# A change to a kernel

A Trainium2 kernel in raw Bass. Each change is traced through the code before it is run; then its result is given, and at the end why.

## The inputs

From the reference program:

~~~python
D_MODEL = 2048
BATCH = 1
SEQ = 256
DEPTH = 1
HEAD_DIM = 128
SB_HEADS = 8
DSA_HEADS = 8
IDX_HEADS = 16
IDX_DIM = 64
TOPK_MAX = 256
D_FF = 5632
CONV_WIDTH = 3
Q_BLOCK = 128
ROPE_THETA = 10000.0
NORM_EPS = 1e-6
N_MOD = 6
SB_WIDTH = SB_HEADS * HEAD_DIM
DSA_WIDTH = DSA_HEADS * HEAD_DIM
IDX_Q_WIDTH = IDX_HEADS * IDX_DIM
IN_SPLIT_SIZES = (SB_WIDTH, SB_WIDTH, SB_WIDTH, DSA_WIDTH, DSA_WIDTH, DSA_WIDTH,
                  IDX_Q_WIDTH, IDX_DIM, IDX_HEADS, D_MODEL, D_MODEL)
IN_WIDTH = 3 * SB_WIDTH + 3 * DSA_WIDTH + IDX_Q_WIDTH + IDX_DIM + IDX_HEADS + 2 * D_MODEL
N_META = 16
CONV_W = D_MODEL // 2
N_CONV_GROUPS = 16
CONV_K = 3
RWKV_W = D_MODEL // 2
HEAD_N = 64
N_RWKV_HEADS = RWKV_W // HEAD_N
DECAY_LORA = 96
AAA_LORA = 96
GATE_LORA = 256
FFN_K = 3
RMS_EPS = 1e-6
GN_EPS = 64e-5
DECAY_SCALE = math.exp(-0.5)
CONV_COLS = 3 * CONV_W
RWKV_COLS = 3 * RWKV_W + DECAY_LORA + AAA_LORA + GATE_LORA
IN_COLS = CONV_COLS + RWKV_COLS
def setup_inputs(seed=0):
    out = dict(first_inputs(seed))
    for name, value in second_inputs(seed + 1).items():
        if name != "x":
            out[name + "_2"] = value
    return out
def setup_inputs(seed=0):
    import zlib
    import numpy as np
    out = dict(_drawn_inputs(seed))
    spreads = {}
    factors = {'conv_b': 4.674,
     'w_decay_up_2': 8.0,
     'a_up_2': 3.4,
     'k_k_2': 8.0,
     'ln_x_w_2': 2.995,
     'ln_x_b_2': 7.735}
    for name, (base, spread) in spreads.items():
        noise = np.random.default_rng([zlib.crc32(name.encode()), seed]).standard_normal(out[name].shape)
        drawn = base * np.exp(spread * noise) if base else spread * noise
        out[name] = jnp.asarray(drawn.astype(out[name].dtype))
    for name, factor in factors.items():
        out[name] = (out[name] * factor).astype(out[name].dtype)
    return out
~~~

## The kernel

This version passes the check below. Parts that the changes do not touch are left out, as marked.

~~~python
import math
from contextlib import ExitStack
import numpy as np
import concourse.bass as bass
from concourse import mybir
F32 = mybir.dt.float32
F32R = mybir.dt.float32r
I32 = mybir.dt.int32
ACT = mybir.ActivationFunctionType
ALU = mybir.AluOpType
AX = mybir.AxisListType.X
P = 128
D = 2048
WORK = 18432
KD = D // P
T = 256
META = 16
NT = META + T
# ... lines 19 to 26 left out
SLOT = KH * UNIT
NSLOT = 4
LATE = 512
# ... lines 30 to 54 left out
KW = W // P
# ... lines 56 to 86 left out
    if phase in CROSSED and first(i) and u < 4:
# ... lines 88 to 90 left out
    return 2 if phase in CROSSED and first(i) and s == 0 else 2 * s + 1
# ... lines 92 to 98 left out
    count, before = [0] * NSLOT, {}
    for name, iters, units, slots, dmas in STREAM:
        before[name] = list(count)
# ... lines 102 to 105 left out
    count, before = 0, {}
    for name, iters, units, _, _ in STREAM:
        before[name] = count
# ... lines 109 to 152 left out
def build(nc, A, out):
    before, unit0 = landed_before(), units_before()
    with ExitStack() as ctx:
# ... lines 156 to 164 left out
        bank = ctx.enter_context(nc.psum_tensor("bank", [P, 8, 512], F32))
        ring = sb("ring", [P, NSLOT, SLOT])
        whi_at = cursor[0]
        whi = sb("whi", [P, 2, SLOT], F32R)
        wlo = sb("wlo", [P, 2, SLOT], F32R)
        res = sb("res", [P, KD, NT])
        hx_at = cursor[0]
        hx = sb("hx", [P, KD, 2, NT], F32R)
        hhi, hlo = hx[:, :, 0, :], hx[:, :, 1, :]
        hT = sb("hraw", [P, KD, 2, NT], at=hx_at)[:, :, 1, :]
# ... lines 175 to 182 left out
        consts = sb("consts", [P, cwidth])
# ... lines 184 to 191 left out
        rms = sb("rms", [P, NT], at=xs_at + 4 * 4 * NT)
# ... lines 193 to 206 left out
        work = sb("work", [P, WORK])
# ... lines 208 to 219 left out
        def carve(*shapes, of=None):
            at, views, whole = 0, [], work if of is None else of
# ... lines 222 to 236 left out
        def weights(slot, k, n):
            return ring[:, slot, 0:k * n].rearrange("p (k n) -> p k n", k=k)
        def parts(u, k, n):
            return tuple(w[:, u % 2, 0:k * n].rearrange("p (k n) -> p k n", k=k) for w in (whi, wlo))
        params_in, consts_in = sem("params_in"), sem("consts_in")
        x_loaded = sem("x_loaded")
        landed = [sem(f"landed{s}") for s in range(NSLOT)]
        hi_done, lo_done, used = sem("hi_done"), sem("lo_done"), sem("used")
        x_hi, x_lo = sem("x_hi"), sem("x_lo")
        tile_done = sem("tile_done")
        h_scaled, h_hi, h_lo, h_meta = sem("h_scaled"), sem("h_hi"), sem("h_lo"), sem("h_meta")
        y_hi, y_lo = sem("y_hi"), sem("y_lo")
        ada_used = sem("ada_used")
        late_landed = [sem(f"late_landed{n}") for n in range(NSLOT)]
# ... lines 251 to 253 left out
        rms_ready, gated, gates_spilled, gates_landed = (
            sem(n) for n in ("rms_ready", "gated", "gates_spilled", "gates_landed"))
# ... lines 256 to 259 left out
        squared, summed, rooted = (sem(n) for n in ("squared", "summed", "rooted"))
# ... lines 261 to 272 left out
        c_landed, c_ready = sem("c_landed"), sem("c_ready")
# ... lines 274 to 297 left out
        def multiplied(eng, phase, u, i):
            eng.wait_ge(used, twice(phase, u, i) + 2)
        def twice(phase, u, i):
            return i * (2 * PLAN[phase][2]) + 2 * (unit0[phase] + u)
        def half_of(t, u, h, n):
            return t[:, u % 2, h * SLOT // 2:(h * SLOT + n) // 2]
        def round_half(phase, u, i, h, n=SLOT):
            if h == 0:
                arrived(nc.scalar, phase, u, i)
# ... lines 307 to 320 stand in the diff
        def is_split(pe, phase, u, h, i):
            pe.wait_ge(lo_done, twice(phase, u, i) + (h + 1))
        KI_N = KH * 144
        def first_half_read(eng, phase):
            eng.wait_ge(used, twice(phase, PLAN[phase][2] - 1, PLAN[phase][1] - 1) + 1)
        def all_read(eng, phase):
            multiplied(eng, phase, PLAN[phase][2] - 1, PLAN[phase][1] - 1)
# ... lines 328 to 341 left out
        def round_x(phase, u, i, srcs):
            if isinstance(i, int) and i == 0 and u < 2:
                pass
            else:
                nc.scalar.wait_ge(used, twice(phase, u, i) - 2)
# ... lines 347 to 352 left out
        def rest_x(phase, u, i, srcs):
            nc.vector.wait_ge(x_hi, x_number(phase, u, i) + 1)
            at = 0
            for src in srcs:
                n = src.shape[-1]
                last = nc.vector.tensor_tensor(xlo[:, u % 2, at:at + n], src, xhi[:, u % 2, at:at + n].bitcast(F32), ALU.subtract)
                at += n
            last.then_inc(x_lo, 1)
        def threefold(out_ap, a, b, start, stop):
            kw = dict(skip_group_check=True)
            nc.tensor.matmul(out_ap, a[0], b[0], start=start, stop=False, **kw)
            nc.tensor.matmul(out_ap, a[0], b[1], start=False, stop=False, **kw)
            return nc.tensor.matmul(out_ap, a[1], b[0], start=False, stop=stop, **kw)
        def twofold(b, a, x, start, stop):
            kw = dict(skip_group_check=True)
# ... lines 368 to 378 left out
        mergedT = work[:, 4 * KW * T:6 * KW * T].rearrange("p (k t) -> p k t", k=KD)
# ... lines 380 to 382 left out
        kiT = lowT[:, 12, :]
        relu = lowT[:, 13:16, :].rearrange("p a t -> p (a t)")
        posf = lowT[:, 12, :]
        posi = lowT[:, 13, :].bitcast(I32)
        small = small[:, 0, :]
        c_all = work[:, 6 * KW * T - 5 * LATE:6 * KW * T - 5 * LATE + D]
# ... lines 389 to 394 stand in the diff
        wo_ring = work[:, 0:NSLOT * LATE].rearrange("p (a n) -> p a n", a=NSLOT)
        past, seen = const("past"), const("seen")
        assert UP_END <= WORK - 3 * LATE
        gates_at = 2 * 8 * T + KD * T + 2 * KD * T
        gates = work[:, gates_at:gates_at + 2 * T].rearrange("p (a t) -> p a t", a=2)
        assert gates_at + 4 * T <= WORK - 2 * LATE
        ropeA, ropeB = work[:, gates_at:gates_at + 2 * T], work[:, gates_at + 2 * T:gates_at + 4 * T]
# ... lines 402 to 416 left out
        tiles = work[:, 0:7 * KW * NT].rearrange("p (k t) -> p k t", k=7 * KW)
# ... lines 418 to 425 left out
        raM, bM, kM, vM = carve((8, 2, C), (8, C), (8, C), (8, C), of=ring[:, 0:2, :].rearrange("p a n -> p (a n)"))
        NMs = (NM0, NM1)
        NL_meta, TT_meta, G_meta = carve((8, P), (8, C), (8, C), of=ring[:, 2, :])
        NM_meta, = carve((8, C), of=ring[:, 3, :])
# ... lines 430 to 439 left out
        spare_const = consts[:, cw["past"][0]:cw["seen"][1]]
        per_token, per_token2 = spare_const[:, 0:NT], spare_const[:, NT:2 * NT]
        zt = bs
        halves_of_p = [slice(0, C), slice(C, P)]
# ... lines 444 to 458 left out
        def pairs_of(at, g):
            return slice(at + 2 * (g - 1), at + 2 * g)
# ... lines 461 to 472 left out
        def phase_end(eng, n, meet=True, stands_for=1):
            eng.drain().then_inc(phase_done, stands_for)
            if meet:
                eng.wait_ge(phase_done, 3 * n)
        @block.sync
        def _(sp):
# ... lines 479 to 506 stand in the diff
                    return lo_done, twice(name, u, i) + 2
                def body(i):
                    for u in range(per):
                        if first(i) and u < slots:
                            if free[u] is not None:
                                sp.wait_ge(*free[u])
                        else:
                            sp.wait_ge(*read(u - slots, i))
                        for dst, src in units(u, i):
                            sp.dma_start(dst, src).then_inc(landed[u % slots], 16)
                repeat(sp, count, body)
                for s in range(slots):
                    free[s] = read(per - slots + s, count - 1)
# ... lines 520 to 537 left out
            phase("sb", halves_of("sb", A["w_in"], lambda s: SB_OFF + s * W, UNIT))
            wv = feature_major(A["w_in"])
            def ki_units(u, i):
                w144, k = weights(u, KH, 144), slice(u * KH, (u + 1) * KH)
# ... lines 542 to 545 left out
            phase("qi", halves_of("qi", A["w_in"], lambda s: QI_OFF + s * UNIT, 0))
            phase("dsa", halves_of("dsa", A["w_in"], lambda s: DSA_OFF + s * W, UNIT))
            def merge_units(u, i):
                if u >= 2:
                    return half_unit(A["w_oab"], u, u, i * UNIT)
                return half_unit(A["w_in"], u, u, i * UNIT + (GATE_OFF + D))
            phase("merge", merge_units)
            phase("wo", row_units(A["w_oab"]))
            def up_units(name, w):
                return halves_of(name, w, lambda s: (s % 2) * F + (s // 2) * UNIT, 2 * UNIT)
            phase("up", up_units("up", A["w_up"]))
            phase("down", row_units(A["w_down"]))
            w2 = A["w_in_2"]
            phase("rkv", halves_of("rkv", w2, lambda s: RW_OFF + s * UNIT, W))
            def lora_units(u, i):
                k = slice((u % 2) * KH, (u % 2 + 1) * KH)
# ... lines 562 to 565 left out
            sp.wait_ge(*free[3])
            sp.dma_start(ring[0:LORA, 3, 0:W], A["w_decay_up_2"]).then_inc(lora_landed, 16)
            sp.dma_start(ring[0:LORA, 3, W:2 * W], A["a_up_2"]).then_inc(lora_landed, 16)
            phase("conv2", halves_of("conv2", w2, lambda s: s * W, UNIT))
            sp.wait_ge(loraup_tiles, 2 * KW)
            sp.wait_ge(w1_done, 1)
            sp.dma_start(weights(3, 2, W), feature_major(A["g_up_2"])).then_inc(lora_landed, 16)
            free[3] = (gate_tiles, KW)
            free[0] = free[1] = (tok_done, 4)
            free[2] = (y_done, 1)
            def mix_units(u, i):
                v = feature_major(A["w_out_2"])[:, 2 * u:2 * u + 2, :]
                return [(weights(u % NSLOT, 2, W), v[:, :, i * W:(i + 1) * W])]
            phase("mix2", mix_units)
            phase("up2", up_units("up2", A["w_gate_up_2"]))
            phase("down2", row_units(A["w_down_2"]))
            multiplied(sp, "up2", PLAN["up2"][2] - 1, PLAN["up2"][1] - 1)
            sp.dma_start(g_rows[:], A["g_rows"]).then_inc(params_in, 16)
            for b in range(8):
                t, q = b // 4, b % 4
                sp.wait_ge(tile_done, TOLD["result"] + b + 1)
                sp.dma_start(out[:, t, q * 512:(q + 1) * 512], weighed[:, b, :]).then_inc(stored, 16)
            sp.wait_ge(stored, 8 * 16)
        norms = {"act": 0, "pe": 0, "dve": 0}
# ... lines 590 to 593 left out
        def row_made(eng, b):
            if b in (5, 7):
                eng.wait_ge(used, twice("down2", PLAN["down2"][2] - 1, PLAN["down2"][1] - 1) + (b - 3) // 2)
            else:
                eng.wait_ge(f_done, 6 * (KF - 1) + (1, 2, 3, 4, 5, None, 6)[b])
        def square_tiles(n, ks, src, ready=None):
            for k in ks:
                if ready:
                    ready(k)
                squares_made["act"] += 1
                nc.scalar.activation(sq[:, k, 0:n], src(k), ACT.Square).then_inc(squared, 1)
        def load_root_table():
            n = norms["act"]
            nc.scalar.activation(root_table[:, n:n + 1], epsc[:, 0:1], ACT.Sqrt)
        def norm_root(act, n):
            norms["act"] += 1
            act.wait_ge(summed, norms["act"])
            nc.scalar.activation(rms[:, 0:n], bank[:, 0, 0:n], ACT.Sqrt, scale=1.0 / D, bias=epsc[:, 0:1]).then_inc(rooted, 1)
        def norm_pe(pe, n, free=None, free_squares=1, added=False):
            if free:
                pe.wait_ge(*free)
            made = squares_made["pe"]
            squares_made["pe"] += KD
            ks = [0] + list(range(KD // 2, KD)) if added else list(range(KD))
            for k in ks:
# ... lines 619 to 624 left out
        def root_of_groups(act, n, norm):
            width, _ = token_groups(n)
            norms["act"] += 1
            act.wait_ge(summed, 2 * norm)
            nc.scalar.activation(rms[:, 0:width], bank[:, 0, 0:width], ACT.Sqrt, scale=1.0 / D, bias=epsc[:, 0:1]).then_inc(rooted, 1)
        def sums_by_group(pe, n, free, free_squares=1, added=False):
            width, starts = token_groups(n)
            pe.wait_ge(*free)
            made = squares_made["pe"]
            squares_made["pe"] += KD
            ks = [0] + list(range(KD // 2, KD)) if added else list(range(KD))
            for k in ks:
                pe.wait_ge(squared, made + max(KD // 2 + 1 if added else free_squares, k + 1))
                for g, at in enumerate(starts):
                    last = nc.tensor.matmul(bank[32 * g:32 * g + 32, 0, 0:width], ones[:, 0:32], sq[:, k, at:at + width],
                                            start=k == 0, stop=k == KD - 1, skip_group_check=True)
            last.then_inc(summed, 1)
        def spread_groups(pe, n, norm):
            width, starts = token_groups(n)
            pe.wait_ge(rms_ready, norm + 1)
            for g, at in enumerate(starts):
                last = nc.tensor.matmul(bank[:, 7, at:at + width], const("ident")[:, 32 * g:32 * g + 1].to_broadcast([P, P]), rms[:, 0:width],
                                        start=True, stop=True, skip_group_check=True)
            last.then_inc(summed, 1)
        def inverse_of_groups(dve, n):
            width, _ = token_groups(n)
            norms["dve"] += 1
            dve.wait_ge(rooted, norms["dve"])
            nc.vector.reciprocal(rms[:, 0:width], rms[:, 0:width]).then_inc(rms_ready, 1)
        handed = {"act": 0, "dve": 0}
        def hand_act(n, shift=None, before_last=None, beside={}):
            m = handed["act"]
            handed["act"] += 1
            for k in range(KD):
# ... lines 659 to 663 left out
                if shift is None:
                    ins = nc.scalar.activation(hhi[:, k, 0:n], hT[:, k, 0:n], ACT.Copy)
                else:
                    ins = nc.scalar.activation(hhi[:, k, 0:n], hT[:, k, 0:n], ACT.Identity, bias=shift[:, k:k + 1])
                ins.then_inc(h_hi, 1)
        def hand_scaled(src, g, n, k):
            nc.vector.scalar_tensor_tensor(hT[:, k, 0:n], src[:, k, :], g[:, k:k + 1], bank[:, 7, 0:n], ALU.mult, ALU.mult)\
                .then_inc(h_scaled, 1)
        def hand_rest(n, shift, k):
            nc.vector.wait_ge(h_hi, KD * handed["dve"] + k + 1)
            nc.vector.scalar_tensor_tensor(hlo[:, k, 0:n], hT[:, k, 0:n], shift[:, k:k + 1],
                                           hhi[:, k, 0:n].bitcast(F32), ALU.add, ALU.subtract).then_inc(h_lo, 1)
        x1 = res[:, :, META:NT]
        h1 = (hhi[:, :, 0:T], hlo[:, :, 0:T])
        hx1 = hx[:, :, :, 0:T]
        @block.tensor
        def _(pe):
# ... lines 681 to 683 left out
            def keep_warm(b, count):
                for _ in range(count):
                    nc.tensor.matmul(bank[:, b, 0:T], ones[:], consts[:, 0:T], start=True, stop=True)
            def tile_handed(k):
                pe.wait_ge(h_lo, KD * (handed_on[0] - 1) + k + 1)
            def hand_over(quarter):
# ... lines 690 to 703 stand in the diff
            def halves(quarter, k=KH):
                return range(quarter % 2 * (k // 2), (quarter % 2 + 1) * (k // 2))
            def project(phase, n, i, token_major, dst, between=None):
                for quarter in range(4):
                    half = quarter // 2
                    if first(i) and n == 0 and quarter == 0 and phase == "sb":
                        pe.wait_ge(gated, 1)
                    is_split(pe, phase, 2 * n + half, quarter % 2, i)
                    w = parts(half, KH, UNIT)
                    for t in range(2):
                        tt = slice(t * P, (t + 1) * P)
                        for k in halves(quarter):
                            kk_ = half * KH + k
                            to, start, stop = bank[:, dst, t * T:(t + 1) * T], kk_ == 0 and t == 0, half == 1 and k == KH - 1
                            if token_major:
                                a, b = [x[:, kk_, tt] for x in h1], [x[:, k, :] for x in w]
                            else:
                                a, b = [x[:, k, tt] for x in w], [x[:, kk_, :] for x in h1]
                            last = threefold(to, a, b, start, stop)
                    last.then_inc(used, 1)
# ... lines 724 to 765 left out
            for quarter in range(4):
                half = quarter // 2
                is_split(pe, "ki", half, quarter % 2, 0)
                w = [half_of(x, half, quarter % 2, KI_N).rearrange("p (k n) -> p k n", k=KH // 2) for x in (whi, wlo)]
                tiles_in = [(k, quarter * (KH // 2) + k) for k in range(KH // 2)]
                for k, kk_ in tiles_in:
                    threefold(bank[:, 0, 0:T], [x[:, k, 0:P] for x in w], [x[:, kk_, :] for x in h1], kk_ == 0, kk_ == KD - 1)
                for k, kk_ in tiles_in:
                    last = threefold(bank[0:IDX_HEADS, 0, T:2 * T], [x[:, k, P:144] for x in w], [x[:, kk_, :] for x in h1],
                                     False, kk_ == KD - 1)
                last.then_inc(used, 1)
# ... lines 777 to 790 left out
            for s in range(4):
                pe.wait_ge(*qi_free[s])
                for quarter in range(4):
# ... lines 794 to 801 left out
                    last.then_inc(used, 1)
# ... lines 803 to 852 left out
            def merge(i):
# ... lines 854 to 857 left out
                for quarter in range(4):
# ... lines 859 to 866 left out
                    last.then_inc(used, 1)
# ... lines 868 to 871 left out
                for s, b in enumerate((OUT_A, OUT_B)):
# ... lines 873 to 875 left out
                    for h in range(2):
# ... lines 877 to 884 left out
                        last.then_inc(used, 1)
            repeat(pe, 8, merge)
            phase_end(pe, 6, meet=False, stands_for=4)
            def quarter_of_pair(phase, s, u, quarter, i, rhs, width, free, wide=False):
# ... lines 889 to 913 left out
                last.then_inc(used, 1)
# ... lines 915 to 919 left out
            def token_sums(n):
                pe.wait_ge(tok_squared, KD * n)
                cols = slice(0 if n == 1 else MIX_AT, NT)
                for k in range(KD):
                    part = slice(k % 4 * 32, k % 4 * 32 + 32)
                    last = nc.tensor.matmul(bank[part, 6, cols], ones[:, 0:32], tok_squares[:, k, cols], start=k < 4, stop=k >= KD - 4,
                                            skip_group_check=True)
# ... lines 927 to 974 left out
            def by_rows_to_tokens(phase, bank_free):
                _, count, per, _, _ = PLAN[phase]
                def body(i):
                    for u in range(per):
                        pe.wait_ge(x_lo, x_number(phase, u, i) + 1)
                        for t in range(2):
                            a = [xs[:, u % 2, n, t * P:(t + 1) * P] for n in range(2)]
                            for q in range(4):
# ... lines 983 to 988 left out
                                last.then_inc(used if t == 1 and q % 2 else f_done, 1)
                repeat(pe, count, body)
            def by_rows(phase, bank_free):
                _, count, per, _, _ = PLAN[phase]
                def body(i):
                    for u in range(per):
                        pe.wait_ge(x_lo, x_number(phase, u, i) + 1)
                        b = [xs[:, u % 2, n, 0:T] for n in range(2)]
                        for h in range(2):
# ... lines 998 to 1004 left out
                            last.then_inc(used, 1)
# ... lines 1006 to 1019 left out
            linear("up", lambda s: (hx1, T, True), free=lambda i, q: pe.wait_ge(joined, i * 8 + (q - 7)))
# ... lines 1021 to 1315 left out
            gup = ring[:, 3, 0:2 * W].rearrange("p (k n) -> p k n", k=2)
# ... lines 1317 to 1358 left out
            def mix(i):
                for u in range(8):
                    pe.wait_ge(x_lo, x_number("mix2", u, i) + 1)
                    w = parts(u, 2, W)
                    for k in range(2):
                        is_split(pe, "mix2", u, k, i)
                        for m in range(KW):
# ... lines 1366 to 1370 left out
                            last = threefold(bank[:, m, 0:NMIX], [x[:, k, m * P:(m + 1) * P] for x in w],
                                             [x[:, u % 2, k * NMIX:(k + 1) * NMIX] for x in (xhi, xlo)], u == 0 and k == 0,
                                             u == 7 and k == 1)
                        last.then_inc(used, 1)
# ... lines 1375 to 1387 left out
                if b // 2 % 2 == 0:
                    pe.wait_ge(gate_scaled, 40 + b // 4 * 2 + b % 2 + 1)
                else:
                    pe.wait_ge(joined, UP_TILES + 40 + b // 4 * 2 + b % 2 + 1)
            by_rows_to_tokens("down2", pair_read)
            phase_end(pe, 22, meet=False)
            phase_end(pe, 23)
# ... lines 1395 to 1407 stand in the diff
            def modulation(k):
                act.wait_ge(ada_used, 2 * k + 2)
                nc.scalar.activation(mod[:, 0, k:k + 1], mod[:, 0, k:k + 1], ACT.Identity, bias=param("b_ada", k))
                step(nc.scalar.activation(gain[:, 0, k:k + 1], mod[:, 1, k:k + 1], ACT.Identity, scale=param("g_mix", k),
                                          bias=mod[:, 2, k:k + 1]))
# ... lines 1413 to 1419 stand in the diff
                        nc.scalar.activation(c_chunk[n], c_all[:, n * LATE:(n + 1) * LATE], ACT.Copy).then_inc(c_ready, 1)
# ... lines 1421 to 1427 stand in the diff
            round_unit("sb", 0, 0)
            for q in range(2):
                act.wait_ge(used, twice("ga", KD - 1, 0) + q + 1)
                nc.scalar.activation(gate_a[:, q * KW:(q + 1) * KW, :].rearrange("p a t -> p (a t)"),
                                     bank[:, 4 * q:4 * q + 4, :].rearrange("p b t -> p (b t)"), ACT.Sigmoid).then_inc(gated, 1)
                if q == 0:
                    round_unit("sb", 1, 0)
# ... lines 1435 to 1456 left out
            def sb(i, last):
                if not first(i):
                    step.begin(i - 1, 2)
                round_unit("sb", 2, i)
                round_unit("sb", 3, i)
# ... lines 1462 to 1470 left out
                round_unit("sb", 4, i)
                round_unit("sb", 5, i)
# ... lines 1473 to 1479 left out
                ahead(round_unit, "sb", i, last)
# ... lines 1481 to 1491 left out
            ahead(round_unit, "ki", 0, True)
            sb_weights(4)
            for u in range(2, 8):
                round_unit("qi", u, 0)
                if u == 3:
                    attended(4, o_done, yaT)
            def head_relus(h0, h1):
                for h in range(h0, h1):
# ... lines 1500 to 1539 left out
            def merge(i, last):
                if first(i):
                    act.wait_ge(y_lo, 1)
                    for n in range(2, NCHUNK):
                        act.dma_start(c_late[n], A["c_rows"][:, n * LATE:(n + 1) * LATE]).then_inc(c_landed, 16)
# ... lines 1545 to 1549 left out
                if first(i):
                    act.wait_ge(c_landed, 48)
# ... lines 1552 to 1594 left out
            square_tiles(T, range(KD), lambda k: x1[:, k, :], lambda k: act.wait_ge(tile_done, TOLD["wo"] + k + 1))
            root_of_groups(act, T, 1)
            round_half("up", 1, 0, 1)
            act.dma_start(res[:, :, 0:META], A["metaT"]).then_inc(x_loaded, 16)
# ... lines 1599 to 1651 left out
            nc.scalar.activation(hhi[:, :, 0:META], hT[:, :, 0:META], ACT.Copy).then_inc(h_meta, 1)
            by_rows_act("down", lambda u, i: [tile(actT, i * 4 + u)], (acted, KF))
            phase_end(act, 10, meet=False)
            def hand_raw(ready, src, dst, g, then=None):
                for f in range(KD):
                    act.wait_ge(tile_done, ready + f + 1)
                    nc.scalar.activation(dst(hhi, f), src(f), ACT.Copy, scale=g[:, f:f + 1]).then_inc(h_hi, 1)
# ... lines 1659 to 1827 left out
            def mix(i, last):
# ... lines 1829 to 1834 left out
                for u in range(2, 8):
# ... lines 1836 to 1838 left out
                    round_unit("mix2", u, i)
                    if last and u == 4:
                        square_tiles(NMIX, range(KW), lambda k: mixT[:, k, MIX_AT:NT], lambda k: act.wait_ge(evac["mix2"], k + 1))
                if last:
                    load_root_table()
                    round_unit("up2", 0, 0)
                    round_half("up2", 1, 0, 0)
                else:
                    for u in range(2):
                        round_x("mix2", u, i + 1, src(u))
                        round_unit("mix2", u, i + 1)
            rotated(act, 2, mix)
            phase_end(act, 18, meet=False)
            square_tiles(NMIX, range(KW, KD), lambda k: mixT[:, k, MIX_AT:NT], lambda k: act.wait_ge(evac["mix2"], k + 1))
            root_of_groups(act, NMIX, 2)
            round_half("up2", 1, 0, 1)
            phase_end(act, 19, meet=False)
            hand_raw(TOLD["mixed"], lambda f: with_halo(res, f), with_halo, param("g_pre_ffn"))
# ... lines 1857 to 1878 left out
            for b in range(8):
# ... lines 1880 to 1882 left out
                if b % 4 == 3:
                    act.wait_ge(f_squared, b + 1)
                    step(nc.scalar.activation(f_squares[:, 0, 0:4], f_sums[:, 4 * t:4 * t + 4], ACT.Copy, accum_out=f_means[:, t:t + 1]))
                    nc.scalar.activation(f_means[:, t:t + 1], f_means[:, t:t + 1], ACT.Sqrt, scale=1.0 / D, bias=epsc[:, 0:1])\
                        .then_inc(rooted, 1)
            phase_end(act, 23)
        @block.vector
        def _(dve):
# ... lines 1891 to 1916 left out
            def ada_sum(u):
                dve.wait_ge(ada_landed[u % ADA_SLOTS], 16 * (u // ADA_SLOTS + 1))
                row = ada_tile(u)
                nc.vector.scalar_tensor_tensor(row, row, 1.0, c_all, ALU.mult, ALU.mult,
                                               accum_out=mod[:, u % 2, u // 2:u // 2 + 1]).then_inc(ada_used, 1)
            def scale_tile(k):
                nc.vector.tensor_tensor(hT[:, k, 0:T], x1[:, k, :], rms[:, 0:T], ALU.mult).then_inc(h_scaled, 1)
            ada_sum(0)
# ... lines 1925 to 1946 stand in the diff
            rest_unit("sb", 1, 0)
            dve.wait_ge(consts_in, 32)
            phase_end(dve, 1, meet=False)
            phase_end(dve, 2, meet=False)
            turn(0)
            turn(1)
            dve.wait_ge(c_ready, 3)
            def late_sum(before, j, c, cs, at, ring_=late_ring):
                n = j % NSLOT
                dve.wait_ge(late_landed[n], before * (16 // NSLOT) + 16 * (j // NSLOT + 1))
# ... lines 1957 to 1985 left out
            def sb_differences(i):
                for e in range(2):
                    dve.wait_ge(s_done, i * 2 + (e - 1))
                    nc.vector.tensor_tensor(s_b[:, e, :], s_a[:, e, :], bank[:, 6 + e, 0:384], ALU.subtract)\
# ... lines 1990 to 2144 left out
            nc.vector.tensor_tensor(yas[:, :, 1, :], yaT, yas[:, :, 0, :].bitcast(F32), ALU.subtract).then_inc(y_lo, 1)
            def y_rest(h):
                ks = slice(h * KW // 2, (h + 1) * KW // 2)
                dve.wait_ge(y_hi, 2 + h)
                nc.vector.tensor_tensor(ybs[:, ks, 1, :], ybT[:, ks, :], ybs[:, ks, 0, :].bitcast(F32), ALU.subtract).then_inc(y_lo, 1)
# ... lines 2150 to 2214 left out
            def add_gated(phase, gate):
                for f in range(KD):
# ... lines 2217 to 2220 left out
                    nc.vector.scalar_tensor_tensor(x1[:, f, :], bank[:, f // 2, (f % 2) * T:(f % 2 + 1) * T], gate[:, f:f + 1],
                                                   x1[:, f, :], ALU.mult, ALU.add).then_inc(tile_done, 1)
# ... lines 2223 to 2233 left out
            for at in range(KD + 2):
# ... lines 2235 to 2242 left out
                if at in (9, 10, 11, 14):
                    rest_half("up", *{9: (1, 0, 0), 10: (1, 0, 1), 11: (2, 0, 0), 14: (2, 0, 1)}[at])
            handed["dve"] += 1
            phase_end(dve, 8, meet=False)
            def linear_dve(phase, read, inverses=None, then=None, beside=None):
                _, count, per, _, _ = PLAN[phase]
                def body(i, last):
# ... lines 2250 to 2261 left out
                    for s in range(2 if crossed else 0, per // 2):
                        if s == 2 and first(i) and phase == "up2":
                            for quarter in range(4):
                                dve.wait_ge(res_turned, 2 * quarter + 2)
                                take_turned(quarter, 1, nc.vector.tensor_copy).then_inc(turned_back, 1)
                                rest_half(phase, 6 + quarter // 2, i, quarter % 2)
# ... lines 2268 to 2318 left out
            dve.wait_ge(late_used, 4 * LATE_ROWS + NCHUNK * KD)
            late_total(LATE_ROWS, LATE_ROWS + KD)
            step(nc.vector.tensor_scalar(mod[:, 5, :], mod[:, 5, :], 1.0, None, ALU.add))
            phase_end(dve, 9, meet=False)
            gf, gp, gm = param("g_final"), param("g_pre_mix"), param("g_pre_ffn")
            nc.vector.tensor_tensor(twice_scaled[:], gf, gp, ALU.mult)
            nc.vector.tensor_tensor(gf_squared[:], gf, gf, ALU.mult)
            lo = pw["mu_rkv"][0]
            nc.vector.tensor_scalar(omu[:], params[:, lo:lo + 28], -1.0, 1.0, ALU.mult, ALU.add)
            nc.vector.tensor_scalar(omka[:], param("k_a"), -1.0, 1.0, ALU.mult, ALU.add)
            dve.wait_ge(x_loaded, 32)
            meta_gain = gp.unsqueeze(2).to_broadcast([P, KD, META])
            nc.vector.tensor_tensor(hT[:, :, 0:META], res[:, :, 0:META], meta_gain, ALU.mult).then_inc(h_scaled, 1)
            dve.wait_ge(h_meta, 1)
            nc.vector.tensor_tensor(hlo[:, :, 0:META], hT[:, :, 0:META], hhi[:, :, 0:META].bitcast(F32), ALU.subtract)
            by_rows_dve("down", lambda u, i: [tile(actT, i * 4 + u)])
            def rest_raw(src, dst, g, k):
                dve.wait_ge(h_hi, KD * handed["dve"] + k + 1)
                nc.vector.scalar_tensor_tensor(dst(hlo, k), src(k), g[:, k:k + 1], dst(hhi, k).bitcast(F32),
                                               ALU.mult, ALU.subtract).then_inc(h_lo, 1)
            def behind_halo(x, f):
# ... lines 2340 to 2342 left out
            for at in range(KD + 3):
                if at == 0:
                    first_half_read(dve, "down")
                if at == KW:
                    rest_half("rkv", 1, 0, 0)
                    all_read(dve, "down")
                if at < KD:
                    nc.vector.scalar_tensor_tensor(x1[:, at, :], bank[:, at // 2, (at % 2) * T:(at % 2 + 1) * T], mod[:, 5, at:at + 1],
                                                   x1[:, at, :], ALU.mult, ALU.add).then_inc(tile_done, 1)
                if at >= 3:
                    rest_raw(lambda f: x1[:, f, :], behind_halo, twice_scaled, at - 3)
                if at == KW + 3:
                    rest_half("rkv", 1, 0, 1)
# ... lines 2356 to 2359 left out
            def token_inverses(n):
                dve.wait_ge(tok_taken, 3 if n == 1 else 6)
                cols = slice(0 if n == 1 else MIX_AT, NT)
                step(nc.vector.reciprocal(per_token[:, cols], per_token[:, cols]))
                if n == 1:
# ... lines 2365 to 2369 left out
                    step(nc.vector.reciprocal(second, second))
# ... lines 2371 to 2389 left out
            def norm_first(k0, k1):
                for k in range(k0, k1):
                    nc.vector.scalar_tensor_tensor(x1[:, k, :], x1[:, k, :], param("g_final", k), first_inverse, ALU.mult, ALU.mult)\
# ... lines 2393 to 2411 left out
            def beside_conv2(k):
# ... lines 2413 to 2416 left out
                elif k < 4:
                    half = slice(4 * (k - 2), 4 * (k - 1))
# ... lines 2419 to 2424 left out
                elif k == 8:
                    dve.wait_ge(kk_rooted, 1)
                    nc.vector.reciprocal(per_head, per_head).then_inc(kk_inverse, 1)
# ... lines 2428 to 2434 left out
                elif k == 20:
# ... lines 2436 to 2440 left out
                    nc.vector.tensor_tensor(lw[:, :, 0:META], cums[:, :, 0:META], lw[:, :, 0:META], ALU.subtract).then_inc(cum_done, 1)
# ... lines 2442 to 2585 left out
            dve.wait_ge(lo_done, twice("conv2", 5, 3) + 2)
# ... lines 2587 to 2674 left out
            nc.vector.reciprocal(y_heads, y_heads).then_inc(kk_inverse, 1)
# ... lines 2676 to 2714 left out
            def add_mixed(at):
# ... lines 2716 to 2719 left out
                if 0 <= k < KD:
                    step.wait()
                    nc.vector.tensor_tensor(res[:, k, MIX_AT:NT], res[:, k, MIX_AT:NT], mixT[:, k, MIX_AT:NT], ALU.add).then_inc(tile_done, 1)
# ... lines 2723 to 2773 left out
            def inverse(t):
                dve.wait_ge(rooted, norms["dve"] + t + 1)
# ... lines 2776 to 2798 left out
        def _(pool):
            pool.wait_ge(phase_done, 3 * 2)
            def late_loads(before, count, row, starts=False, ring_=late_ring):
                for j in range(count):
                    if not starts or j >= NSLOT:
                        pool.wait_ge(late_used, before + (j + 1 - NSLOT))
# ... lines 2805 to 2807 left out
                    nc.gpsimd.dma_start(ring_[:, j % NSLOT:j % NSLOT + 1, :], v[:, :, c * LATE:(c + 1) * LATE])\
                        .then_inc(late_landed[j % NSLOT], 16)
# ... lines 2810 to 2817 left out
            pool.wait_ge(consts_in, 32)
# ... lines 2819 to 2823 left out
            pool.wait_ge(lo_done, twice("conv2", 3, 3) + 2)
# ... lines 2825 to 2827 left out
            pool.wait_ge(lo_done, twice("conv2", 4, 3) + 2)
            nc.gpsimd.memset(vM, 0.0).then_inc(zeroed, 1)
            for g in range(NG):
                for l in range(levels(g)):
# ... lines 2832 to 2834 left out
                    if n == 1:
                        pool.wait_ge(used, twice("conv2", 5, 3) + 2)
# ... lines 2837 to 2917 left out
~~~

## The check

Each version is built for the chip and then run in the instruction-level simulator with its race detector on. The run must end, and the outputs must be finite and agree with the reference within bounds. A version can fail by a data race, a semaphore race, a deadlock, NaN or inf, wrong values, a read of memory that it has not written, or a refusal by the build. The simulator fills memory that was never written with NaN and refuses most reads of bytes that still belong to an earlier tile. The race detector takes semaphore waits and drains, with what follows from them, as order. Queue order serves between TensorE's matmuls and transposes, except in the row-tile case below; on another engine it does not order a compute instruction's write after an earlier compute instruction's read, whatever the distance. It also counts as data races, when nothing orders them, two engines on one PSUM bank and 32-partition quadrant, reads included; two matmuls from different row tiles of one tiling mode into one bank and quadrant; and two Pool instructions in which different Q7 cores both read or both write the same 16 partitions, the cores being counted from each operand's start partition. A wait on an engine's compute instruction covers its earlier compute instructions. Most reads of SBUF or PSUM bytes last written under another tensor's name are refused, padding included.

## Change 1, to the kernel above

~~~diff
--- before.py
+++ after.py
@@ -307,14 +307,14 @@
             if unit0[phase] or u >= 2 or not isinstance(i, int) or i:
                 nc.scalar.wait_ge(used, twice(phase, u, i) + (h - 3))
             nc.scalar.activation(half_of(whi, u, h, n), ring[:, u % PLAN[phase][3], h * n // 2:(h + 1) * n // 2], ACT.Copy)\
-                .then_inc(hi_done, 1)
+                .then_inc(hi_done, 2 if phase == "ga" else 1)
         def round_unit(phase, u, i, n=SLOT):
             for h in range(2):
                 round_half(phase, u, i, h, n)
         def rest_half(phase, u, i, h, n=SLOT):
             nc.vector.wait_ge(hi_done, twice(phase, u, i) + (h + 1))
             nc.vector.tensor_tensor(half_of(wlo, u, h, n), ring[:, u % PLAN[phase][3], h * n // 2:(h + 1) * n // 2],
-                                    half_of(whi, u, h, n).bitcast(F32), ALU.subtract).then_inc(lo_done, 1)
+                                    half_of(whi, u, h, n).bitcast(F32), ALU.subtract).then_inc(lo_done, 2 if phase == "ga" else 1)
         def rest_unit(phase, u, i, n=SLOT):
             for h in range(2):
                 rest_half(phase, u, i, h, n)
@@ -389,6 +389,7 @@
         c_chunk = [work[:, WORK - 2 * LATE:WORK - LATE], work[:, WORK - LATE:WORK]]
         c_late = c_chunk + [consts[:, cw["past"][0]:cw["past"][0] + LATE], work[:, WORK - 3 * LATE:WORK - 2 * LATE]]
         yb_at = KW * T
+        h_raw = work[:, 6 * KW * T:8 * KW * T].rearrange("p (k t) -> p k t", k=KD)
         gate_a = work[:, 0:KD * T].rearrange("p (a t) -> p a t", a=KD)
         def ada_tile(u):
             return work[:, u % ADA_SLOTS * D:(u % ADA_SLOTS + 1) * D]
@@ -479,28 +480,27 @@
             def ada_row(u):
                 f = u % 2 * KD + u // 2
                 return feature_major(A["w_ada_turned"])[:, f:f + 1, :]
-            sp.dma_start(c_all, A["c_rows"]).then_inc(c_landed, 16)
             def load_ada(u):
                 if u >= ADA_SLOTS:
                     sp.wait_ge(ada_used, u - ADA_SLOTS + 1)
                 sp.dma_start(ada_tile(u).unsqueeze(1), ada_row(u)).then_inc(ada_landed[u % ADA_SLOTS], 16)
+            sp.dma_start(res[:, :, META:NT], A["xT"]).then_inc(x_loaded, 16)
+            sp.dma_start(c_all, A["c_rows"]).then_inc(c_landed, 16)
             load_ada(0)
             load_ada(1)
-            sp.dma_start(res[:, :, META:NT], A["xT"]).then_inc(x_loaded, 16)
             sp.dma_start(params[:], A["params"]).then_inc(params_in, 16)
             for k in range(KD):
                 if k >= NSLOT:
-                    sp.wait_ge(lo_done, twice("ga", k - NSLOT, 0) + 2)
+                    sp.wait_ge(used, twice("ga", k - NSLOT, 0) + 2)
                 sp.dma_start(weights(k % NSLOT, 1, D), feature_major(A["w_in"])[:, k:k + 1, GATE_OFF:GATE_OFF + D])\
                     .then_inc(landed[k % NSLOT], 16)
                 for u in (2 * k + 2, 2 * k + 3):
                     if u < 2 * KD:
                         load_ada(u)
-                if k == 4:
-                    sp.dma_start(consts[:], A["consts"]).then_inc(consts_in, 16)
+            sp.dma_start(consts[:], A["consts"]).then_inc(consts_in, 16)
             sp.wait_ge(ada_used, 2 * KD)
             sp.dma_start(posi, A["pos"]).then_inc(consts_in, 16)
-            free = [(lo_done, twice("ga", KD - NSLOT + s, 0) + 2) for s in range(NSLOT)]
+            free = [(used, twice("ga", KD - NSLOT + s, 0) + 2) for s in range(NSLOT)]
             def phase(name, units):
                 _, count, per, slots, _ = PLAN[name]
                 def read(u, i):
@@ -690,14 +690,16 @@
                 pe.wait_ge(h_lo, KD * (handed_on[0] - 1) + (quarter + 1) * (KD // 4))
             handed_on[0] += 1
             for k in range(KD):
-                for h in range(2):
-                    is_split(pe, "ga", k, h, 0)
-                    if h == 0:
-                        tile_handed(k)
-                    for m in range(h * KW, (h + 1) * KW):
-                        last = threefold(bank[:, m // 2, (m % 2) * T:(m % 2 + 1) * T], [x[:, k % 2, m * P:(m + 1) * P] for x in (whi, wlo)],
-                                         [x[:, k, :] for x in h1], k == 0 and m % 2 == 0, False)
-                    last.then_inc(used, 1)
+                is_split(pe, "ga", k, 0, 0)
+                tile_handed(k)
+                for m in range(KW):
+                    last = threefold(bank[:, m // 2, (m % 2) * T:(m % 2 + 1) * T], [x[:, k % 2, m * P:(m + 1) * P] for x in (whi, wlo)],
+                                     [x[:, k, :] for x in h1], k == 0 and m % 2 == 0, False)
+                last.then_inc(used, 1)
+                for m in range(KW, KD):
+                    last = nc.tensor.matmul(bank[:, m // 2, (m % 2) * T:(m % 2 + 1) * T], ring[:, k % NSLOT, m * P:(m + 1) * P],
+                                            h_raw[:, k, :], start=k == 0 and m % 2 == 0, stop=False, skip_group_check=True)
+                last.then_inc(used, 1)
             pe.wait_ge(consts_in, 32)
             phase_end(pe, 1, meet=False)
             phase_end(pe, 2, meet=False)
@@ -1395,13 +1397,14 @@
         @block.scalar
         def _(act):
             step = Steps(act, act_step)
+            act.wait_ge(x_loaded, 16)
+            square_tiles(T, range(KW), lambda k: x1[:, k, :])
             act.wait_ge(c_landed, 16)
             nc.scalar.activation(c_all, c_all, ACT.Silu).then_inc(c_ready, 1)
             act.wait_ge(ones_set, 1)
-            act.wait_ge(x_loaded, 16)
             load_root_table()
-            square_tiles(T, range(KD), lambda k: x1[:, k, :])
-            round_unit("ga", 0, 0)
+            square_tiles(T, range(KW, KD), lambda k: x1[:, k, :])
+            round_half("ga", 0, 0, 0)
             norm_root(act, T)
             act.wait_ge(params_in, 16)
             act.wait_ge(rms_ready, 1)
@@ -1413,7 +1416,7 @@
             modulation(0)
             for k in range(KD):
                 if k:
-                    round_unit("ga", k, 0)
+                    round_half("ga", k, 0, 0)
                 if k == 2:
                     act.wait_ge(c_ready, 1)
                     for n in range(2):
@@ -1421,7 +1424,7 @@
                 act.wait_ge(h_scaled, k + 1)
                 h_of = dict(scale=gain[:, 0, k:k + 1], bias=mod[:, 0, k:k + 1])
                 nc.scalar.activation(hhi[:, k, 0:T], hT[:, k, 0:T], ACT.Identity, **h_of)
-                nc.scalar.activation(hT[:, k, 0:T], hT[:, k, 0:T], ACT.Identity, **h_of).then_inc(h_hi, 1)
+                nc.scalar.activation(h_raw[:, k, :], hT[:, k, 0:T], ACT.Identity, **h_of).then_inc(h_hi, 1)
                 if k + 1 < KD:
                     modulation(k + 1)
             handed["act"] += 1
@@ -1925,22 +1928,20 @@
             ada_sum(1)
             dve.wait_ge(params_in, 16)
             nc.vector.scalar_tensor_tensor(mod[:, 2, :], param("b_ada", KD, 2 * KD), 1.0, param("g_mix"), ALU.add, ALU.mult)
+            norms["dve"] += 1
+            dve.wait_ge(rooted, norms["dve"])
+            nc.vector.reciprocal(rms[:, 0:T], rms[:, 0:T]).then_inc(rms_ready, 1)
+            dve.wait_ge(rms_ready, 1)
             for k in range(KD):
-                if k + 1 < KD:
+                if 0 < k < KD - 1:
                     ada_sum(2 * k + 2)
-                if k:
-                    scale_tile(k)
-                rest_unit("ga", k, 0)
+                scale_tile(k)
+                rest_half("ga", k, 0, 0)
+                dve.wait_ge(h_hi, k + 1)
+                nc.vector.tensor_tensor(hlo[:, k, 0:T], h_raw[:, k, :], hhi[:, k, 0:T].bitcast(F32), ALU.subtract).then_inc(h_lo, 1)
                 if k == 0:
-                    norms["dve"] += 1
-                    dve.wait_ge(rooted, norms["dve"])
-                    nc.vector.reciprocal(rms[:, 0:T], rms[:, 0:T]).then_inc(rms_ready, 1)
-                    ada_sum(3)
-                    dve.wait_ge(rms_ready, 1)
-                    scale_tile(0)
-                dve.wait_ge(h_hi, k + 1)
-                nc.vector.tensor_tensor(hlo[:, k, 0:T], hT[:, k, 0:T], hhi[:, k, 0:T].bitcast(F32), ALU.subtract).then_inc(h_lo, 1)
-                if 0 < k < KD - 1:
+                    ada_sum(2)
+                if k < KD - 1:
                     ada_sum(2 * k + 3)
             handed["dve"] += 1
             rest_unit("sb", 0, 0)
~~~

### Trace

1. Hunks, in order.
 - `round_half` and `rest_half`: `hi_done` and `lo_done` rise by 2 for "ga".
 - `h_raw`: a new view of `work`, columns 6\*KW\*T to 8\*KW\*T.
 - sync: xT is loaded first, then `c_rows`. Ring reuse in "ga" and the `free` list wait on `used`. `consts` is loaded after the loop.
 - tensor: each "ga" unit does m 0..7 by `threefold`, then m 8..15 by one plain matmul of `ring` and `h_raw`.
 - scalar: squares 0..7 are made before the `c_landed` and `ones_set` waits. Only half 0 of each "ga" unit is rounded. The raw tile goes to `h_raw`.
 - vector: the reciprocal comes ahead of the loop, `ada_sum` is reordered, half 0 only is split, and `hlo` is made from `h_raw`.

2. Counts of `hi_done` and `lo_done`. "ga" is unit 0, so `twice` = 2u. Formerly each unit gave 1+1, and now a single half gives 2. After u=0 the value is 2, after u=7 it is 16, after u=15 it is 32. `rest_half` waits for 2u+1, which only unit u's jump to 2u+2 can satisfy; `is_split(pe, "ga", k, 0, 0)` waits for 2k+1 on the same footing. "sb" begins at twice=32, so its first wait is 33, met by its own first increment. The totals agree.

3. Can `whi` be overwritten early? For u≥2 `round_half` waits `used` ≥ 2u-3. u=2 needs 1, the first increment of unit 0, given after the last `threefold` that reads `whi[0]`. u=15 needs 27, unit 13's first increment. The second group does not read `whi` or `wlo`, so that value suffices. "sb" unit 0 waits 29 for h=0 (unit 14's first) and 30 for h=1; unit 1 waits 31 and 32. `wlo` is written after `hi_done`, which follows the same wait.

4. Ring. PE now reads `ring[:, k % NSLOT]` directly. Does a wait cover its landing? Half 0 still runs `arrived(nc.scalar, ...)`, and the DMA's full count is for the whole row; scalar→`hi_done`→vector→`lo_done`→PE carries it. For reuse, k=4 waits `used` ≥ 2, after PE's last read of slot 0; k=15 waits 24, the end of unit 11. Scalar and vector reads of the slot precede `lo_done`, which precedes that PE work. The `free` list waits 26, 28, 30 and 32. The chain covers all three readers.

5. `h_raw` itself. W is 1024, so KW=8: columns 12288 to 16384, 4096 = 16×256, inside `WORK` 18432. `c_all` is 9728 to 11776; `c_chunk` begins at 17408; `gates`/rope begin at 16384; `gate_a` ends at 4096. For ada tiles, at most four 2048-column slots fit below `c_all`. No printed overlap with these. Scalar writes tile k, then `h_hi`; vector reads it after `h_hi` ≥ k+1, then gives `h_lo`; PE's `tile_handed(k)` waits `h_lo` ≥ k+1. Each tile is written once.

6. `posi`, a DMA target in `lowT[:, 13, :]`, goes out once `ada_used` reaches 32. That happens at vector k=14, where only PE unit 12's first half is ordered (through `hi_done` of 14). Could it land on `h_raw` tile 13 while PE unit 13 still reads? `lowT`'s address is left out. The line `sp.wait_ge(ada_used, 2 * KD)` before that DMA protects bytes of ada tiles or `c_all`, all below 11776, which suggests tile 13 of `lowT` lies there, not at 15616. No printed line shows a collision; this remains a risk.

7. `hlo` and `hT` are the same bytes (`hx` slot 1). Scalar reads `hT[k]` twice, the second with `h_hi`; vector then writes `hlo[k]`. PE reads the `hx` name, last written as `hx`. `hT` is read only by scalar after `scale_tile`. Removing the in-place write leaves no reader of the old raw value in "ga".

8. Vector order. `ada_sum` goes 0, 1; k=0: 2, 3; k=1: 4, 5; k=14: 30, 31; k=15: none. All 32 occur, in order. `modulation(k+1)` needs 2k+4, given at the end of vector trip k. Its `mod[:, 2]` was written before the reciprocal, and scalar waits `rms_ready` first. `scale_tile(0)` follows `dve.wait_ge(rms_ready, 1)`.

9. Deadlock? With four slots, at sync k=1 load 4 needs `ada_used` 1 and load 5 needs 2, both before the loop. At k=2 load 6 needs 3 and load 7 needs 4: vector trip 0, whose weight row 0 was loaded already. At k=15 the weight load needs `used` 24. Scalar trip k rounds before waiting `h_scaled` k+1, and vector scales before waiting `hi_done`. `c_rows` precedes the ada loads on sync, with no wait before it. No cycle.

10. PSUM and values. m=8..15 fill banks 4..7; `start` at k=0 for even m clears the bank once, and odd m then overwrites on clear bits. Both operands are fp32 in SBUF, with contraction over 128 partitions and N=256. The plain fp32 product of w and h replaces hi/lo sums, no less accurate. Scalar evacuates banks 0..3 at `used` 31 and 4..7 at 32, matching the two increments. `gate_a` covers ada tiles, whose last read precedes `h_lo` 16.

11. `ones`. Early squares mean `squared` up to 8 no longer implies scalar's `ones_set` wait. Does PE wait for it itself? The call of `norm_pe` is left out, though it takes a `free` pair. `epsc` is read in `load_root_table()`, still after `ones_set`. `squared` 9..16 come after it too. Undecided from print.

12. Late `consts`. The printed early waits are `consts_in` ≥ 32, after "ga" on PE and after the sb split on vector. With two 16-increments, 32 means both landed.

13. Weighing: no printed line shows a fault. The riskiest new access is PE's read of `h_raw`, closed by `tile_handed(k)` for its data; its later overwrite by `posi` rests on the unprinted place of `lowT`. `ones` for the first sums is the second risk. Either would be a data race. A pass is the likelier forecast.

Verdict before the run: it passes the check (chance of passing: 66 in 100).

### Result

The version passed the check.

## Why change 1 passed

A near version failed with a semaphore race:

~~~text
SemaphoreRace: Activation (I-12320) waits for semaphore $102 x_loaded >= 16, which can be met by SP (I-85) (incremented it to 16) and also by SP (I-88) (incremented it to 32): on hardware the wait may pass after either.
~~~

From that version to this one (the hunks that bear on the fault; 4 others are left out):

~~~diff
--- before.py
+++ after.py
@@ -480,15 +481,11 @@
                 f = u % 2 * KD + u // 2
                 return feature_major(A["w_ada_turned"])[:, f:f + 1, :]
-            def load_x(half):
-                ks = slice(half * KW, (half + 1) * KW)
-                sp.dma_start(res[:, ks, META:NT], A["xT"][:, ks, :]).then_inc(x_loaded, 16)
             def load_ada(u):
                 if u >= ADA_SLOTS:
                     sp.wait_ge(ada_used, u - ADA_SLOTS + 1)
                 sp.dma_start(ada_tile(u).unsqueeze(1), ada_row(u)).then_inc(ada_landed[u % ADA_SLOTS], 16)
-            load_x(0)
+            sp.dma_start(res[:, :, META:NT], A["xT"]).then_inc(x_loaded, 16)
             sp.dma_start(c_all, A["c_rows"]).then_inc(c_landed, 16)
             load_ada(0)
-            load_x(1)
             load_ada(1)
             sp.dma_start(params[:], A["params"]).then_inc(params_in, 16)
@@ -1407,5 +1404,4 @@
             act.wait_ge(ones_set, 1)
             load_root_table()
-            act.wait_ge(x_loaded, 32)
             square_tiles(T, range(KW, KD), lambda k: x1[:, k, :])
             round_half("ga", 0, 0, 0)
@@ -2332,5 +2328,5 @@
             nc.vector.tensor_scalar(omu[:], params[:, lo:lo + 28], -1.0, 1.0, ALU.mult, ALU.add)
             nc.vector.tensor_scalar(omka[:], param("k_a"), -1.0, 1.0, ALU.mult, ALU.add)
-            dve.wait_ge(x_loaded, 48)
+            dve.wait_ge(x_loaded, 32)
             meta_gain = gp.unsqueeze(2).to_broadcast([P, KD, META])
             nc.vector.tensor_tensor(hT[:, :, 0:META], res[:, :, 0:META], meta_gain, ALU.mult).then_inc(h_scaled, 1)
~~~

The weakest place is scalar's early start: `act.wait_ge(x_loaded, 16)` now stands directly before `square_tiles(T, range(KW), ...)`. It holds because one DMA, `sp.dma_start(res[:, :, META:NT], A["xT"]).then_inc(x_loaded, 16)`, brings the whole of x, so no other increment can meet 16. The next one, `metaT`, is issued by scalar after that wait has passed, and `dve.wait_ge(x_loaded, 32)` then needs both (16 + 16).

The near version split x into `load_x(0)` and `load_x(1)` on that same semaphore, with no wait on the first before the second was issued. Its message names this: Activation's wait for `x_loaded >= 16` "can be met by SP (I-85)" and also by SP (I-88), which took it to 32. Its later `act.wait_ge(x_loaded, 32)` could not repair the first wait, and vector's total was 48.

The message supplies the rule. The Trainium skill's DMA page agrees: a DMA's engines finish independently and each adds 1, so with two DMAs in flight on one semaphore the later one's increments can fill the earlier one's count. By that page the near version's squares could read x before it landed on a chip; not run there.

The trace in hindsight. The forecast was right. Steps 2 to 5 and 7 to 10 support it with counts (for example `used` 27 for unit 13's first increment, and `h_raw` at columns 12288 to 16384). The real risk was missed: no step counts `x_loaded`, though step 1 notes that xT is loaded first and that squares move earlier. Step 6 rested on the left-out place of `lowT`, steps 5 and 9 on the left-out `ADA_SLOTS`, and step 11 on the left-out `norm_pe` call. In the simulator the pass rules out the two doubts as faults: `posi` over `h_raw` and the first sums' use of `ones` raised no race. It does not show which unseen line closes them.

To carry over. When a change moves a consumer ahead of other waits or splits a load, list every DMA that increments the awaited semaphore and check that each one the wait does not count is ordered after the wait or after the increments that it counts.
